# A change to a kernel

A Trainium2 kernel in raw Bass. Each change is traced through the code before it is run; then its result is given, and at the end why.

## The inputs

From the reference program:

~~~python
D_MODEL = 1024
BATCH = 1
SEQ = 256
DEPTH = 1
CHUNK = 64
N_HEADS_A = 4
HEAD_DIM_A = 64
WIDTH_A = N_HEADS_A * 2 * HEAD_DIM_A
Q_BLOCK = 128
N_HEADS_B = 8
HEAD_DIM_B = 64
WIDTH_B = N_HEADS_B * HEAD_DIM_B
N_PREV_CHUNKS = 8
REL_CLIP = 128
IN_COLS = 3 * WIDTH_A + 3 * WIDTH_B + 2 * D_MODEL
N_EXPERTS = 32
TOP_K = 4
D_FF = 1024
SWIGLU_ALPHA = 1.702
SWIGLU_LIMIT = 7.0
EXPERT_BLOCK = 128
DEEPNORM_ALPHA = (2 * DEPTH) ** 0.25
DEEPNORM_BETA = (8 * DEPTH) ** -0.25
LN_EPS = 1e-5
DEPTH_2 = 2
CONV_DIM = D_MODEL // 2
CONV_WIDTH = 3
HG_HEADS = 4
HG_DK = 128
HG_DV = (D_MODEL // 2) // HG_HEADS
HG_FDIM = HG_HEADS * HG_DK
HG_WIDTH = HG_HEADS * HG_DV
SB_HEADS = 16
SB_HEAD_DIM = D_MODEL // SB_HEADS
SB_WIDTH = SB_HEADS * SB_HEAD_DIM
D_FF_2 = 4 * D_MODEL
N_EVEN = (DEPTH_2 + 1) // 2
N_ODD = DEPTH_2 // 2
AB_IN = 3 * CONV_DIM + 2 * HG_FDIM + 2 * HG_WIDTH
AB_MIX = CONV_DIM + HG_WIDTH
EPS = 1e-6
_drawn_inputs = setup_inputs
def setup_inputs(seed=0):
    out = dict(first_inputs(seed))
    for name, value in second_inputs(seed + 1).items():
        if name != "x":
            out[name + "_2"] = value
    return out
def setup_inputs(seed=0):
    import zlib
    import numpy as np
    out = dict(_drawn_inputs(seed))
    spreads = {}
    factors = {'b_gate': 8.0,
     'lambda_q1': 24.707,
     'lambda_k1': 3.845,
     'lambda_q2': 4.682,
     'lambda_k2': 6.963,
     'subln_w': 5.234,
     'rel_bias': 8.0,
     'w_branch_b': 2.9,
     'b_router': 8.0,
     'b_exp_in': 8.0,
     'b_exp_out': 8.0,
     'norm_mix_2': 4.687,
     'norm_mlp_2': 23.16,
     'hg_norm_2': 64.0,
     'lb_logits_2': 7.597,
     'q_norm_2': 200.0,
     'k_norm_2': 200.0,
     'w_qkv_2': 8.0,
     'w_out_c_2': 8.0}
    for name, (base, spread) in spreads.items():
        noise = np.random.default_rng([zlib.crc32(name.encode()), seed]).standard_normal(out[name].shape)
        drawn = base * np.exp(spread * noise) if base else spread * noise
        out[name] = __import__('jax').numpy.asarray(drawn.astype(out[name].dtype))
    for name, factor in factors.items():
        out[name] = (out[name] * factor).astype(out[name].dtype)
    return out
~~~

## The kernel

This version passes the check below. Parts that the changes do not touch are left out, as marked.

~~~python
import math
from contextlib import ExitStack
import concourse.bass as bass
import concourse.mybir as mybir
F32 = mybir.dt.float32
F32R = mybir.dt.float32r
I32 = mybir.dt.int32
ALU = mybir.AluOpType
ACT = mybir.ActivationFunctionType
AX = mybir.AxisListType.X
ds = bass.ds
P = 128
D = 1024
S = 256
TT = S // P
KT = D // P
COLS = 512
CK = 4
RING = 4
AHEAD = 2
LOADED = AHEAD + RING
# ... lines 22 to 26 left out
HA, DA = 4, 64
HB = 8
# ... lines 29 to 32 left out
E = 32
TOPK = 4
# ... lines 35 to 38 left out
        self.nc, self.ctx, self.dram = nc, ctx, dram
        self.chunk = 0
        self.chain = 0
        self.parts = 0
    def sb(self, name, shape, dt=F32, ctx=None):
        return (ctx or self.ctx).enter_context(self.nc.sbuf_tensor(name, shape, dt))
    def sem(self, name):
        return self.ctx.enter_context(self.nc.semaphore(name))
# ... lines 47 to 83 left out
def make(nc, ctx, dram):
# ... lines 85 to 88 left out
        c.xth = c.sb("xth", [P, KT, S], F32R, ctx=early)
        c.xtl = c.sb("xtl", [P, KT, S], F32R, ctx=early)
# ... lines 91 to 97 left out
    c.psum = ctx.enter_context(nc.psum_tensor("banks", [P, 8, COLS], F32))
    c.bank = [c.psum[:, b, :] for b in range(8)]
    c.arrived = [c.sem(f"arrived{s}") for s in range(RING)]
    c.high_ready = c.sem("high_ready")
    c.low_ready = c.sem("low_ready")
# ... lines 103 to 109 left out
    c.silu = c.sb("silu_c", [P, KT, PANELS - 1 + GROUP])
    c.fold = c.sb("fold", [P, GROUP])
    c.summed = c.sem("mod_summed")
    c.folded = c.sem("mod_folded")
    c.mod_rows = nc.dram_tensor("mod_rows", [2 * PANELS, COLS], F32).ap()
# ... lines 115 to 122 left out
def load_chunk(c, sp, n, slot, src, whole=False):
    if not isinstance(n, int) or n >= RING:
        sp.wait_ge(c.used if whole else c.low_ready, n - RING + 1)
    sp.dma_start(c.raw[:, slot], src).then_inc(c.arrived[slot], 16)
# ... lines 127 to 138 left out
def split_low_half(c, dve, n, h, done):
    rows = slice(h * CK // 2, (h + 1) * CK // 2)
# ... lines 141 to 143 left out
def multiply_by_tiles(c, pe, n, k0, first_banks, last_banks, xh=None, xl=None):
    xh, xl = xh or c.xth, xl or c.xtl
    for m in range(TT):
        toks = slice(m * P, m * P + P)
        for chunk, banks in ((n, first_banks), (n + 1, last_banks)):
            pe.wait_ge(c.low_ready, chunk + 1)
            for k in range(CK):
                for j, (x, w) in enumerate(((xh, c.wh), (xh, c.wl), (xl, c.wh))):
                    mm = pe.matmul(banks[m][:, :], x[:, k0 + k, toks], w[:, chunk % RING, k], start=False,
                                   stop=k == CK - 1 and j == 2, skip_group_check=True)
            mm.then_inc(c.tile_used if m == 0 else c.used, 1)
def multiply_rows(c, pe, n, slot, k0, banks, first, last, xh=None, xl=None, long=False, turn=None,
# ... lines 156 to 158 left out
    for k in ks:
        if turn is not None and k % 2 == 0:
            pe.wait_ge(c.xl_ready, turn + (k0 + k) // 2 + 1)
        for m in range(len(banks)):
            toks = slice(m * P, m * P + P)
            for j, (x, w) in enumerate(((xh, c.wh), (xh, c.wl), (xl, c.wh))):
                mm = pe.matmul(banks[m][:, :], x[:, k0 + k, toks], w[:, slot, k],
                               start=first and k == 0 and j == 0, stop=last and k == CK - 1 and j == 2,
                               skip_group_check=long)
    if ks[-1] == CK - 1:
        mm.then_inc(c.used, 1)
def multiply_tile(c, pe, n, slot, k0, bank, m, first, done=None, last=True, turn=None):
    pe.wait_ge(c.low_ready, n + 1)
    toks = slice(m * P, m * P + P)
    for k in range(CK):
        if turn is not None and k % 2 == 0:
            pe.wait_ge(c.xl_ready, turn + FOR_ROWS.index((m, (k0 + k) // 2)) + 1)
        for j, (x, w) in enumerate(((c.xth, c.wh), (c.xth, c.wl), (c.xtl, c.wh))):
            mm = pe.matmul(bank[:, :], x[:, k0 + k, toks], w[:, slot, k], start=first and k == 0 and j == 0,
# ... lines 178 to 180 left out
def multiply_cols(c, pe, n, slot, k0, banks, first, last, xh=None, xl=None, turn=None, ready=(1, 2, 3, 4), half=None):
    xh, xl = xh or c.xth, xl or c.xtl
    pe.wait_ge(half or c.low_ready, 1 if half else n + 1)
    for k in range(CK):
# ... lines 185 to 188 left out
        for b in range(COLS // P):
            out = banks[b // 2][:, (b % 2) * S:(b % 2) * S + S]
            cols = slice(b * P, b * P + P)
            for j, (w, x) in enumerate(((c.wh, xh), (c.wh, xl), (c.wl, xh))):
                mm = pe.matmul(out, w[:, slot, k, cols], x[:, k0 + k, :],
# ... lines 194 to 196 left out
def linked(c, dve, ins):
    c.chain += 1
    ins.then_inc(c.vec_step, 1)
    dve.wait_ge(c.vec_step, c.chain)
# ... lines 201 to 205 left out
def layer_norm_dve(c, dve, v, x, gain, shift):
# ... lines 207 to 215 left out
    for m in range(TT):
        last = dve.scalar_tensor_tensor(x[:, m], x[:, m], c.mv[:, m, 0:1], gain, ALU.subtract, ALU.mult)
    linked(c, dve, last)
    dve.wait_ge(c.rs_ready, v + 1)
    for m in range(TT):
        last = dve.scalar_tensor_tensor(x[:, m], x[:, m], c.rs[:, m:m + 1], shift, ALU.mult, ALU.add)
    linked(c, dve, last)
def turn_pe(c, pe, v, x, banks, kt=KT):
# ... lines 224 to 229 left out
def turn_columns_pe(c, pe, x, at, banks, kt=4):
# ... lines 231 to 236 left out
def turn_act(c, act, v, banks, kt=KT, at=0):
# ... lines 238 to 241 left out
def turn_dve(c, dve, v, banks, kt=KT, at=0):
    for b in range(kt // 2):
        dve.wait_ge(c.xh_ready, v + b + 1)
        part = slice(at + 2 * b, at + 2 * b + 2)
        dve.tensor_tensor(c.xtl[:, part, :], banks[b][:, :].rearrange("p (k s) -> p k s", k=2),
                          c.xth[:, part, :].bitcast(F32), ALU.subtract).then_inc(c.xl_ready, 1)
def turned_all(c, pe, v, kt=KT):
    pe.wait_ge(c.xl_ready, v + kt // 2)
PANEL = 2
PANELS = 6 * D // COLS
GIVEN = 8
GIVEN_IN = (0, 0, 0, 0, 1, 1, 2, 1, 2, 1)
class ModPart:
    def __init__(self, c, layer, first, count, bank, rows, sums, name):
        self.layer, self.first, self.count, self.bank = layer, first, count, bank
        self.chunks = PANEL * count
        self.W = c.chunk
        c.parts += 1
        self.stored = 16 * c.parts
        self.number = c.parts
        self.sums = sums
        self.rows = rows
        self.loaded = c.sem(name + "bias_loaded")
        self.done = c.sem(name + "done")
        self.early = 0
        self.given = 0
    def number_of(self, j):
        return self.W + j - self.early
def ada_source(c, layer, j):
    return rows_cols(c.dram["ada_w_2"][layer], j % 2 * 512, j // 2 * COLS)
GROUP = 32
def mod_chunk(c, pe, part, j):
    if j >= part.chunks:
        return
    n = part.number_of(j)
    pe.wait_ge(c.arrived[n % RING], (n // RING + 1) * 16)
    mod_product(c, pe, part, j, c.raw[:, n % RING]).then_inc(c.used, 1)
def keep_busy(c, pe, bank, count):
    for _ in range(count):
        pe.matmul(bank[:, 0:P], c.ident[:, :], c.ident[:, :], start=True, stop=True, skip_group_check=True)
def mod_product(c, pe, part, j, rows):
    p, h = j // PANEL, j % PANEL
    for k in range(CK):
        mm = pe.matmul(c.bank[part.bank][k * GROUP:k * GROUP + GROUP, :],
# ... lines 286 to 289 left out
def mod_sums_dve(c, dve, part):
    dve.wait_ge(c.used, part.W + part.chunks - part.early)
    dve.tensor_copy(part.sums, c.bank[part.bank]).then_inc(c.summed, 1)
def mod_fold_pe(c, pe, part):
    pe.wait_ge(c.summed, part.number)
    pe.matmul(c.bank[part.bank][0:GROUP, :], c.fold[:, :], part.sums, start=True, stop=True
              ).then_inc(c.folded, 1)
def mod_passed(c, eng, split_ready, part):
    eng.wait_ge(c.used, part.W + part.chunks - part.early)
    eng.sem_inc(split_ready, part.chunks - part.early)
def mod_bias_load(c, act, part):
    lo = part.first * COLS
    act.dma_start(part.rows, c.dram["ada_b_2"][part.layer, lo:lo + part.count * COLS].rearrange(
        "(j n) -> j n", n=COLS)).then_inc(part.loaded, 16)
def mod_bias_dve(c, dve, part):
    dve.wait_ge(c.folded, part.number)
    dve.wait_ge(part.loaded, 16)
    dve.tensor_tensor(part.rows, c.bank[part.bank][0:part.count, :], part.rows, ALU.add).then_inc(part.done, 1)
def mod_turn_pe(c, pe, part, n):
    pe.wait_ge(part.done, 1)
# ... lines 310 to 320 left out
def mod_store_act(c, act, part):
    act.wait_ge(part.done, 1)
    row = part.layer * PANELS + part.first
    act.dma_start(c.mod_rows[row:row + part.count, :], part.rows).then_inc(c.mod_stored, 16)
# ... lines 325 to 329 left out
def phase_in(c):
    nc, d = c.nc, c.dram
    W = c.chunk
    panels = 10
    after = panels * 2
# ... lines 335 to 338 left out
    c.subln = c.sb("subln", [P, 128], ctx=c.mix)
    c.lam = c.sb("lam", [P, 4], ctx=c.mix)
# ... lines 341 to 347 stand in the diff
    x_loaded = [c.sem(f"x_loaded{m}") for m in range(TT)]
    bias_loaded = c.sem("bias_loaded")
# ... lines 350 to 358 left out
    cols_turned = c.sem("in_cols_turned")
    evacuated = c.sem("in_evacuated")
# ... lines 361 to 369 stand in the diff
        return sum(GIVEN_IN[0:p + 1])
    with ExitStack() as local, nc.Block() as block:
        with ExitStack() as early:
            given_rows = [c.sb("given0", [P, CK, COLS], ctx=early)]
            given_rows.append(c.sb("given1", [P, CK, COLS], ctx=early))
# ... lines 375 to 384 left out
        def _(sp):
# ... lines 386 to 408 left out
            for n in range(LOADED, after + RING):
                if n % 2 == 0 and n // 2 - 2 < panels:
                    p = n // 2 - 2
                    for i in range(given_last(p - 1), given_last(p)):
# ... lines 413 to 416 left out
                        else:
                            sp.wait_ge(c.given_taken, i - 1)
                        sp.dma_start(given_rows[i % 2][:, :, :], ada_source(c, 0, i)).then_inc(given_loaded[i % 2], 16)
# ... lines 420 to 424 left out
        def _(pool):
# ... lines 426 to 430 left out
            def done(ins):
# ... lines 432 to 435 left out
            pool.memset(c.silu[:, :, :], 0.0).then_inc(silu_zero, 1)
            pool.memset(selector, 0.0).then_inc(silu_zero, 1)
# ... lines 438 to 501 left out
        def _(dve):
# ... lines 503 to 531 left out
            def given_chunk(i):
# ... lines 533 to 540 left out
                for k in range(CK):
                    scale = c.silu[:, h * CK + k, PANELS - 1:PANELS]
# ... lines 543 to 550 left out
            for p in range(panels):
# ... lines 552 to 580 left out
                for b in range(2):
# ... lines 582 to 588 left out
                    else:
                        g = slice((p - 6) * COLS, (p - 5) * COLS)
                        last = dve.tensor_tensor(c.gates[:, b, g], banks[b][:, :], c.gates[:, TT - 1, g], ALU.add)
# ... lines 592 to 623 left out
ATTENDED = 2 * HA + HB
def load_first(c, sp, n):
    layer, e, which = first_chunks()[n]
# ... lines 627 to 631 left out
    units = ATTENDED
# ... lines 633 to 636 left out
    weighed = c.unit_weighed = c.sem("weighed")
# ... lines 638 to 640 left out
    kept = c.unit_kept = c.sem("kept")
# ... lines 642 to 646 left out
    block = c.block
# ... lines 648 to 654 left out
        total = c.sb("total", [P, 2, 2], ctx=local)
# ... lines 656 to 659 left out
        part = c.first_part = ModPart(c, 0, 0, FIRST_MOD, 7, c.acts[0:FIRST_MOD, :, :].rearrange("p k s -> p (k s)"), a[:, 0].rearrange("p j s -> p (j s)"), "mod0a_")
        part.early = part.given = GIVEN
        W, after = part.W, part.chunks - GIVEN
        @block.sync
        def _(sp):
            wa, wb = d["w_branch_a"][0], d["w_branch_b"][0]
            for n in range(RING, after):
                load_chunk(c, sp, W + n, n % RING, ada_source(c, 0, GIVEN + n), True)
            for n in range(after, after + 4):
                load_chunk(c, sp, W + n, n % RING, rows_cols((wb, wa)[(n - after) // 2], 0, n % 2 * COLS), True)
            sp.wait_ge(maxed, units)
            load_first(c, sp, 1)
            for n in range(after + 4, after + LOADED):
                load_chunk(c, sp, W + n, n % RING, rows_cols(d["w_out"][0], 0, n % 2 * COLS))
                if n == after + 4:
                    sp.wait_ge(kept, units)
                    load_first(c, sp, 0)
            for j, name in enumerate(("ln1_g", "ln1_b")):
                sp.dma_start(norm[:, j, :], d[name][0].partition_broadcast(P)).then_inc(c.ln_loaded, 16)
# ... lines 679 to 855 left out
    c.place = c.sb("place", [P, TT, PASSES, E], ctx=c.moe)
    c.place_of = c.place[:, :, :, :].rearrange("p m b e -> p m (b e)")
def phase_merge(c):
    nc, d = c.nc, c.dram
    W = c.chunk
    after = 8
# ... lines 862 to 876 left out
    block = c.block
    half_used = c.sem("half_used")
    first = c.first_part
    with ExitStack() as local:
# ... lines 881 to 887 left out
        before = c.sb("before", [P, P], ctx=local)
        ones = c.sb("ones", [P, P], ctx=local)
        number = c.sb("number", [P, E], ctx=local)
# ... lines 891 to 894 left out
        gate = c.sb("gate", [P, TT, TOPK], ctx=local)
# ... lines 896 to 901 left out
        def _(sp):
            for n in range(LOADED, after):
                load_chunk(c, sp, W + n, n % RING, rows_cols(w_out, 512, n % 2 * COLS))
            sp.wait_ge(c.mod_stored, first.stored)
            sp.wait_ge(c.mod_turned, 1)
            sp.wait_ge(merged, 4)
            load_first(c, sp, 2)
            for j in range(2):
                sp.wait_ge(c.low_ready, W + after - RING + 2 * j + 2)
                load_first(c, sp, 7 + j)
            for j in range(2):
                sp.wait_ge(c.used, W + after - RING + 2 * j + 2)
                load_first(c, sp, 3 + 2 * j)
                load_first(c, sp, 4 + 2 * j)
            load_first(c, sp, 9)
        @block.gpsimd
        def _(pool):
            pool.wait_ge(c.folded, 1)
            pool.memset(ones[:, :], 1.0).then_inc(tri_step, 1)
            pool.wait_ge(tri_step, 1)
            pool.affine_select(out=before[:, :], in_=ones[:, :], compare_op=ALU.is_gt, fill=0.0, base=0,
                               pattern=[[1, P]], channel_multiplier=-1).then_inc(tri_step, 1)
            pool.wait_ge(tri_step, 2)
            pool.iota(number[:, :], pattern=[[1, E]], base=0, channel_multiplier=0,
                      allow_small_or_imprecise_dtypes=True).then_inc(tri_step, 1)
            pool.iota(c.slot_number[:, :], pattern=[[0, 2], [1, CAP]], base=1, channel_multiplier=0,
                      allow_small_or_imprecise_dtypes=True).then_inc(tri_step, 1)
# ... lines 929 to 1046 left out
        def weights_dve(dve):
# ... lines 1048 to 1052 left out
            for m in range(TT):
                last = dve.tensor_tensor(hit[:, m], hit[:, m], gate[:, m].unsqueeze(2).to_broadcast([P, TOPK, E]),
# ... lines 1055 to 1131 left out
HALF = 64
# ... lines 1133 to 1141 left out
        def sem(signal):
            return c.sem("item_" + signal)
# ... lines 1144 to 1147 left out
        self.weighed = sem("weighed")
# ... lines 1149 to 1176 left out
        bank = c.bank[hid_banks(c, par) + g]
# ... lines 1178 to 1290 left out
def order_of(more, later=True):
# ... lines 1292 to 1300 left out
def phase_experts(c):
    nc, d = c.nc, c.dram
    W = c.chunk
# ... lines 1304 to 1311 left out
    c.weighed = c.sb("weighed", [P, TT, SLOTS], ctx=c.exp)
# ... lines 1313 to 1334 left out
    block = c.block
# ... lines 1336 to 1340 left out
    with ExitStack() as local:
# ... lines 1342 to 1427 left out
        def _(pe):
# ... lines 1429 to 1446 left out
            for m, h, rows in groups:
                pe.matmul(c.bank[2 * m + h], weight_t[rows], bias_out[rows], start=True, stop=False,
                          skip_group_check=True)
# ... lines 1450 to 1493 left out
def spill_bodies(c):
# ... lines 1495 to 1498 left out
    def items(eng, name, body):
        count = eng.alloc_register("spill_seq_" + name)
# ... lines 1501 to 1580 left out
def make_second(c):
    c.gate = c.sb("gate_rows", [P, 2, D], ctx=c.two)
    c.diag = c.sb("diag", [P, TT, P], ctx=c.two)
    c.ht = c.sb("ht", [P, KT, S], ctx=c.two)
    c.gain_cols = c.sb("gain_cols", [P, KT], ctx=c.two)
# ... lines 1586 to 1591 stand in the diff
    c.tile_used = c.sem("tile_used")
    c.tiles = 0
# ... lines 1594 to 1600 left out
def norm_apply_dve(c, dve, v, m, source, gain, shift):
    linked(c, dve, dve.scalar_tensor_tensor(c.x[:, m].rearrange("p (h n) -> p h n", h=2), source, c.mv[:, m, 0:1],
                                            gain.rearrange("p (h n) -> p h n", h=2), ALU.subtract, ALU.mult))
# ... lines 1604 to 1617 left out
    dve.tensor_scalar(c.diag[:, m, :], c.ident[:, :], c.rs[:, m:m + 1], None, ALU.mult).then_inc(c.h_ready, 1)
SCAN_MOD = 4
# ... lines 1620 to 1627 stand in the diff
    for name, count in SECOND:
        if k < count:
# ... lines 1630 to 1636 stand in the diff
                return rows_cols(c.dram[name][0], k % 2 * 512, AB_ORDER[k // 2] * COLS)
            if name in ("out_c_first", "out_c_last"):
                return rows_cols(c.dram["w_out_c_2"][0], 0 if name == "out_c_first" else 512, k * COLS)
            if name == "w_out_ab_2":
                return rows_cols(c.dram[name][0], k // 2 * 512, k % 2 * COLS)
            return rows_cols(c.dram[name][0], k % 2 * 512, k // 2 * COLS)
        k -= count
def taken_whole(c, n):
    k = n - c.second
    for name, count in SECOND:
        if k < count:
# ... lines 1648 to 1654 left out
def load_static(c, sp, first, end):
    for n in range(c.chunk + first, c.chunk + end):
        load_chunk(c, sp, n, n % RING, static_source(c, n), taken_whole(c, n - RING))
# ... lines 1658 to 1680 left out
def chunks(t):
    flat = t.rearrange("p h s -> p (h s)") if len(t.shape) == 3 else t
    return flat.rearrange("p (h c s) -> p h c s", h=HG, c=CH)
def bounds_first_dve(c, dve):
    linked(c, dve, dve.tensor_tensor(c.tail[:, :], c.lb_in[:, 0], c.lb_in[:, 1], ALU.max))
    linked(c, dve, dve.tensor_tensor(c.tail[:, :], c.tail[:, :], c.lb_in[:, 2], ALU.max))
    dve.tensor_tensor(c.lb[:, :, :], c.lb_in[:, :, :], c.tail[:, :].unsqueeze(1).to_broadcast([P, 3, HG]),
                      ALU.subtract).then_inc(c.lb_step, 1)
# ... lines 1689 to 1729 left out
def phase_project_ab(c):
    nc, d = c.nc, c.dram
    W = c.chunk
# ... lines 1733 to 1741 left out
    panels = 7
# ... lines 1743 to 1767 left out
    mod_rows = c.sb("mod1a_rows", [SCAN_MOD, COLS], ctx=cm)
    part = c.scan_part = ModPart(c, 1, 0, SCAN_MOD, 7, mod_rows[:, :], c.kk[1][:, 0:2].rearrange("p h s -> p (h s)"),
                                 "mod1a_")
    part.early = BEFORE
    part.W = c.chunk + 2 * panels
# ... lines 1773 to 1777 left out
    block = c.block
    if True:
        @block.sync
        def _(sp):
            for n in range(BEFORE):
                if n % 2 == 0:
                    sp.wait_ge(ring.used, free(EXPERT_SLOTS - 5 + n // 2))
                sp.dma_start(gap[:, n], ada_source(c, 1, n)).then_inc(gap_loaded[n // 2], 16)
                if n == 0:
                    for j, name in enumerate(("ln2_g", "ln2_b")):
                        sp.dma_start(c.ln2[:, j, :], d[name][0].partition_broadcast(P)).then_inc(c.ln2_loaded, 16)
            for n in range(RING):
                if n % 2 == 0:
                    sp.wait_ge(ring.used, free(EXPERT_SLOTS - 1 - RING // 2 + n // 2))
                load_chunk(c, sp, W + n, (W + n) % RING, static_source(c, W + n))
            spill_sp(sp)
            sp.wait_ge(c.moe_summed, 2)
            sp.wait_ge(c.mod_stored, c.first_part.stored)
            gate_load(c, sp, 0)
            load_static(c, sp, RING, 2 * panels + RING)
        @block.gpsimd
        def _(pool):
            pool.wait_ge(c.moe_summed, 2)
            steps = 0
            def done(x):
# ... lines 1803 to 1876 left out
        def _(dve):
# ... lines 1878 to 1902 left out
            for p in range(panels):
# ... lines 1904 to 1924 left out
                for b in range(2):
# ... lines 1926 to 1930 left out
                    elif p == 2:
                        last = dve.tensor_tensor(c.ac[:, tiles, :], wide, c.ac[:, tiles, :], ALU.mult)
# ... lines 1933 to 1936 left out
                    else:
                        last = dve.tensor_tensor(outs[p][:, b, :], bank, outs[p][:, b, :], ALU.mult)
                last.then_inc(evacuated, 1)
                if p == 2:
# ... lines 1941 to 1945 left out
                    for back in (1, 2):
                        for k in range(4):
                            last = dve.scalar_tensor_tensor(c.ya[:, k, back:S], c.ac[:, k, 0:S - back],
# ... lines 1949 to 1974 left out
def phase_recur(c):
    nc, d = c.nc, c.dram
    W = c.chunk + PANEL * SCAN_MOD - BEFORE
    levels = len(WIDTHS)
    masked = c.sem("masked")
    summed = c.sem("summed")
# ... lines 1981 to 1983 left out
    block = c.block
    with ExitStack() as local:
        qq, kk, key = c.qq, c.kk, c.key
        kk0, kk1 = kk
        part = c.scan_part
        sq = c.sb("hsq", [P, TT, HG], ctx=local)
        @block.sync
        def _(sp):
            load_static(c, sp, RING, part.chunks - BEFORE + 4 + LOADED)
            sp.wait_ge(c.mod_stored, part.stored)
        @block.gpsimd
        def _(pool):
            for l in range(3, levels - 1):
                span_dve(c, pool, l)
        @block.scalar
        def _(act):
# ... lines 2000 to 2014 left out
            for h in range(HG):
                act.wait_ge(c.turned, 24 + h // 2 + 1)
                x = act.activation(c.xth[:, 4 + h, :], c.bank[4 + h // 2][:, h % 2 * S:h % 2 * S + S], ACT.Copy,
                                   scale=c.hnorm[:, h:h + 1])
# ... lines 2019 to 2025 left out
        def _(dve):
# ... lines 2027 to 2064 left out
            for m in range(TT):
                for h in range(HG):
                    head = slice(h * P, h * P + P)
                    last = dve.scalar_tensor_tensor(c.v[:, m, head], c.bank[4 + m][:, head], sq[:, m, h:h + 1],
# ... lines 2069 to 2087 left out
        def _(pe):
            def pairs(l):
# ... lines 2090 to 2094 left out
                for m in range(TT if l < levels - 1 else 1):
                    for h in range(HG):
                        m2 = m if l < levels - 1 else 1
                        mm = pe.matmul(c.bank[2 * (l % 2) + m][:, h * P:h * P + P], k[:, h, m * P:m * P + P],
                                       q[:, h, m2 * P:m2 * P + P], start=True, stop=True)
                mm.then_inc(c.paired, 1)
            def sums(l):
                pe.wait_ge(masked, l + 1)
                for m in range(TT if l < levels - 1 else 1):
                    for h in range(HG):
                        m2 = m if l < levels - 1 else 1
                        mm = pe.matmul(c.bank[4 + m2][:, h * P:h * P + P],
                                       c.h[:, l - levels + 2, (m * HG + h) * P:(m * HG + h + 1) * P],
                                       c.v[:, m, h * P:h * P + P], start=l < levels - 1 and h == 0, stop=True,
                                       skip_group_check=True)
# ... lines 2110 to 2126 left out
    c.chunk = W + 4
# ... lines 2128 to 2148 left out
        self.turn, self.order, self.lead, self.banks = turn, order, lead, banks
        self.layer, self.j = layer, j
# ... lines 2151 to 2170 left out
        part, toks = slice(2 * b, 2 * b + 2), slice(m * P, m * P + P)
# ... lines 2172 to 2208 left out
                                      (c.bank[1], c.bank[4], c.bank[5], c.bank[6])), 0, 0)
def qkv_entry(c):
# ... lines 2211 to 2216 stand in the diff
    c.square_ready = c.sem("square_ready")
    c.act_ready = c.sem("act_ready")
def phase_mlp(c, layer):
    nc, d = c.nc, c.dram
    W = c.chunk
    last_phase = layer == 1
    done = layer * 2 * QUARTERS
    entry = mlp_entry(c, layer)
    n_chunks = QUARTERS * QUARTER
    block = c.block
    with ExitStack() as local:
        c.h = c.sb(f"h_mlp{layer}", [P, TT, D], ctx=local)
        relu = c.sb(f"relu{layer}", [P, 2, CK, S], ctx=local)
# ... lines 2230 to 2235 stand in the diff
        def _(sp):
# ... lines 2237 to 2250 stand in the diff
            def quarter(i, more):
                def high_of(j):
                    if j < QUARTER or more:
                        split_high(c, act, i * QUARTER + (W + j), i * (QUARTER // RING) + ((W + j) // RING + 1),
                                   (W + j) % RING)
                for p in range(2):
                    high_of(2 * p + 2)
                    high_of(2 * p + 3)
                    act.wait_ge(c.used, i * QUARTER + (W + 2 * p + 2))
                    act.wait_ge(c.act_ready, i * 2 + (done + p + 1))
                    act.activation(relu[:, p], panel_banks(p), ACT.Relu).then_inc(c.relu_ready, 1)
                    act.wait_ge(c.relu_ready, i * 2 + (done + p + 3))
                    act.activation(ah[:, CK * p:CK * p + CK, :], relu[:, p], ACT.Square).then_inc(c.act_high, 1)
                for j in range(6, 10):
                    high_of(j)
            with act.Fori(0, QUARTERS - 1) as i:
                quarter(i, True)
            quarter(QUARTERS - 1, not last_phase)
            if not last_phase:
                norm_act(c, act, 1, c.h, qkv_entry(c))
        @block.vector
        def _(dve):
            dve.sem_inc(c.act_ready, 2) if layer == 0 else None
            def quarter(i, more):
                def low_of(j):
                    if j < QUARTER or more:
                        split_low(c, dve, i * QUARTER + (W + j), (W + j) % RING)
# ... lines 2278 to 2283 stand in the diff
                    dve.wait_ge(c.square_ready, i * 2 + (done + p + 1))
                    dve.wait_ge(c.act_high, i * 2 + (done + p + 1))
                    part = slice(CK * p, CK * p + CK)
                    dve.tensor_tensor(al[:, part, :], square[:, :, :], ah[:, part, :].bitcast(F32), ALU.subtract
# ... lines 2288 to 2295 stand in the diff
                add_early_tile_dve(c, dve, banks, c.gate[:, 1])
                for h in range(2):
                    dve.wait_ge(c.used, W + n_chunks - 1 + h)
                    gate_add_dve(c, dve, 1, h, banks[h][1], c.gate[:, 1])
            else:
                gain_dve(c, dve, 1, 0)
                add_tiles_dve(c, dve, 1, W + n_chunks, banks, c.gate[:, 1], qkv_entry(c))
        @block.tensor
        def _(pe):
            for m in range(TT):
                scale_turn_tile_pe(c, pe, entry, TT + 2 * TT * layer, m)
            def quarter(i, first, last):
                for p in range(2):
                    pe.wait_ge(c.relu_ready, i * 2 + (done + p + 1))
                    for h in range(2):
                        j = 2 * p + h
                        multiply_cols(c, pe, i * QUARTER + (W + j), (W + j) % RING, h * CK,
                                      c.bank[4 + 2 * p:6 + 2 * p], h == 0, h == 1,
                                      turn=entry.turn if first and p == 0 else None, ready=BOTH_TILES)
                for h in range(2):
                    pe.wait_ge(c.act_ready, i * 2 + (done + h + 3))
                    for p in range(2):
                        j = 4 + 2 * h + p
                        if not (last and h == 1):
                            multiply_rows(c, pe, i * QUARTER + (W + j), (W + j) % RING, h * CK,
                                          (c.bank[p], c.bank[2 + p]), first and h == 0, False, ah, al, True)
                if last:
                    multiply_by_tiles(c, pe, i * QUARTER + (W + QUARTER - 2), CK, (c.bank[0], c.bank[2]),
                                      (c.bank[1], c.bank[3]), ah, al)
            quarter(0, True, False)
            with pe.Fori(1, QUARTERS - 1) as i:
                quarter(i, False, False)
            quarter(QUARTERS - 1, False, True)
    c.chunk += n_chunks
SB = 16
SD = D // SB
def phase_qkv(c):
    nc, d = c.nc, c.dram
    W = c.chunk
    panels = 6
    gains_loaded = c.sem("gains_loaded")
    evacuated = c.qkv_evacuated = c.sem("qkv_evacuated")
# ... lines 2338 to 2344 stand in the diff
    c.v16 = c.sb("v16", [P, TT, D], ctx=cm)
    c.qt = c.sb("qt", [P, KT, S], ctx=cm)
    c.kt = c.sb("kt", [P, KT, S], ctx=cm)
    c.start = c.sb("start_sb", [P, S], ctx=cm)
    block = c.block
    with ExitStack() as local:
        c.h = c.sb("h_qkv", [P, TT, D], ctx=local)
        tokens = c.sb("qk", [P, 2, TT, D], ctx=local)
        gain = c.sb("qk_gain", [P, 2, SD], ctx=local)
        ss = c.sb("head_ss", [P, TT * SB], ctx=local)
        heads = tokens[:, :, :, :].rearrange("p t m (h n) -> p t (m h) n", n=SD)
# ... lines 2356 to 2360 left out
        def _(sp):
            load_static(c, sp, LOADED, 2 * panels + RING)
        @block.gpsimd
        def _(pool):
            pool.wait_ge(c.x_ready, SEEN + 2 * SEEN_EACH)
            pool.memset(c.start[:, :], 0.0).then_inc(started, 1)
            pool.wait_ge(started, 1)
            pool.affine_select(out=c.start[:, :], in_=c.start[:, :], compare_op=ALU.not_equal, fill=1.0, base=P - 1,
                               pattern=[[-1, S]], channel_multiplier=1).then_inc(started, 1)
            pool.wait_ge(started, 2)
        @block.scalar
        def _(act):
            for j, name in enumerate(("q_norm_2", "k_norm_2")):
                act.dma_start(gain[:, j, :], d[name][0].partition_broadcast(P)).then_inc(gains_loaded, 16)
            for p in range(panels):
                for n in split_with(p):
                    high(c, act, W + n)
                if p in (1, 3):
# ... lines 2379 to 2381 left out
                                   ).then_inc(squares, 1)
                    act.wait_ge(head_rv, t + 1)
# ... lines 2384 to 2390 stand in the diff
        @block.vector
        def _(dve):
            for p in range(panels):
                if p == 1:
                    dve.wait_ge(gains_loaded, 32)
                    linked(c, dve, dve.tensor_scalar(gain[:, 0], gain[:, 0], SD ** -0.5, None, ALU.mult))
# ... lines 2397 to 2400 left out
                if p == panels - 1:
# ... lines 2402 to 2421 left out
        def _(pe):
# ... lines 2423 to 2433 left out
            for p in range(panels):
# ... lines 2435 to 2439 left out
                if p in (3, 5):
                    t = p // 2 - 1
                    pe.wait_ge(normed, t + 1)
                    for k in range(KT):
                        if t == 1 and k % 2 == 0:
                            pe.wait_ge(qk_kept, k // 2 + 1)
# ... lines 2446 to 2448 left out
                        if k % 2:
                            x.then_inc(qk_turned, 1)
    c.chunk += 2 * panels
def phase_stick(c):
# ... lines 2453 to 2459 stand in the diff
    swept = c.sem("swept")
    weighed = c.unit_weighed
# ... lines 2462 to 2464 left out
    kept = c.unit_kept
    edge = c.sem("edge")
    o_high = c.sem("o_high")
    first_used = c.sem("out_c_first_used")
    block = c.block
    with ExitStack() as local:
        c.h = c.sb("h_stick", [P, TT, D], ctx=local)
        beta = c.sb("beta", [P, 3, 2, S], ctx=local)
        rest = c.sb("one_minus_beta", [P, 2, 2, S + 1], ctx=local)
# ... lines 2474 to 2488 stand in the diff
            pool.wait_ge(scored, ATTENDED + 1)
            for m in range(TT):
                pool.memset(rest[:, m, :, P * (m + 1):P * (m + 1) + 1], 0.0).then_inc(edge, 1)
        @block.tensor
        def _(pe):
            def scores(u):
# ... lines 2495 to 2497 left out
                for j in range(2):
                    half = slice(j * 64, j * 64 + 64)
                    mm = pe.matmul(c.bank[2 * m + j][:, 0:w], c.qt[half, u // 2, m * P:m * P + P],
                                   c.kt[half, u // 2, 0:w], start=True, stop=True)
                mm.then_inc(scored, 1)
            def flip(u):
                pe.wait_ge(weighed, ATTENDED + u + 1)
                if u >= 2:
                    pe.wait_ge(keyed, ATTENDED + u - 1)
                for j in range(2):
                    for k in range(u % 2 + 1):
                        t = pe.transpose(c.bank[4 + u % 2][:, (2 * j + k) * P:(2 * j + k) * P + P],
# ... lines 2510 to 2522 stand in the diff
            pe.wait_ge(c.qkv_evacuated, 6)
            pe.wait_ge(c.qk_kept, KT // 2 + 1)
            scores(0)
            for u in range(units):
# ... lines 2527 to 2538 stand in the diff
            pe.wait_ge(broken, units - 1)
# ... lines 2540 to 2546 stand in the diff
            first_half(1, 0)
            first_half(1, 1, first_used)
            mod_turn_pe(c, pe, part, 2)
            pe.wait_ge(kept, ATTENDED + units)
            multiply_by_tiles(c, pe, W, CK, c.bank[0:2], c.bank[2:4])
        @block.scalar
        def _(act):
            mod_bias_load(c, act, part)
            def split(u):
                z = c.psum[:, 2 * (u % 2):2 * (u % 2) + 2, 0:width(u)]
                act.wait_ge(scored, ATTENDED + u + 1)
                if u >= 3:
                    act.wait_ge(flipped, ATTENDED + u - 2)
# ... lines 2560 to 2562 left out
                act.activation(rest[:, u % 2, :, 0:width(u)], z, ACT.Sigmoid, scale=-1.0).then_inc(broken, 1)
            def key(u):
                act.wait_ge(flipped, ATTENDED + u + 1)
                if u >= 2:
                    act.wait_ge(mixed, ATTENDED + u - 1)
                w = width(u)
                act.activation(at[:, u % 2].rearrange("p (j k) -> p j k", j=2)[:, :, 0:w],
                               c.bank[4 + u % 2].rearrange("p (j k) -> p j k", j=2)[:, :, 0:w], ACT.Copy
# ... lines 2571 to 2585 stand in the diff
            high(c, act, W + 1)
            act.wait_ge(c.mod_stored, part.stored)
# ... lines 2588 to 2594 left out
        def _(dve):
            dve.wait_ge(edge, TT)
            def weigh(u):
                w = width(u)
                dve.wait_ge(broken, u + 1)
                if u >= 1:
                    dve.wait_ge(weighed, ATTENDED + u)
                for j in range(2):
                    x = dve.tensor_tensor_scan(later[:, j, 0:w][:, ::-1], rest[:, u % 2, j, 1:w + 1][:, ::-1],
                                               c.start[:, S - w:S][:, ::-1], 0.0, ALU.mult, ALU.add)
                x.then_inc(swept, 1)
                dve.wait_ge(swept, u + 1)
                b = beta[:, u % 3, :, 0:w]
# ... lines 2608 to 2624 stand in the diff
            mod_keep_dve(c, dve, part, 2)
            gain_dve(c, dve, 1, 1)
            dve.wait_ge(c.mod_loaded, 64)
            low(c, dve, W + 2)
            add_tiles_dve(c, dve, 2, W + 2, (c.bank[0:2], c.bank[2:4]), c.gate[:, 0], mlp_entry(c, 1))
            low(c, dve, W + 3)
    c.chunk = W + 2
# ... lines 2632 to 2634 left out
    def _(sp):
        seen = SEEN + 3 * SEEN_EACH
        for m in range(TT):
            for h in range(2):
                cols = slice(h * COLS, h * COLS + COLS)
                sp.wait_ge(c.x_ready, seen + 2 * m + h + 1)
                sp.dma_start(out[0, m * P:m * P + P, cols], c.x[:, m, cols]).then_inc(stored, 16)
        sp.wait_ge(stored, 2 * 16 * TT)
# ... lines 2643 to 2688 left out
~~~

## The check

Each version is built for the chip and then run in the instruction-level simulator with its race detector on. The run must end, and the outputs must be finite and agree with the reference within bounds. A version can fail by a data race, a semaphore race, a deadlock, NaN or inf, wrong values, a read of memory that it has not written, or a refusal by the build. The simulator fills memory that was never written with NaN and refuses most reads of bytes that still belong to an earlier tile. The race detector takes semaphore waits and drains, with what follows from them, as order. Queue order serves between TensorE's matmuls and transposes, except in the row-tile case below; on another engine it does not order a compute instruction's write after an earlier compute instruction's read, whatever the distance. It also counts as data races, when nothing orders them, two engines on one PSUM bank and 32-partition quadrant, reads included; two matmuls from different row tiles of one tiling mode into one bank and quadrant; and two Pool instructions in which different Q7 cores both read or both write the same 16 partitions, the cores being counted from each operand's start partition. A wait on an engine's compute instruction covers its earlier compute instructions. Most reads of SBUF or PSUM bytes last written under another tensor's name are refused, padding included.

## Change 1, to the kernel above

~~~diff
--- before.py
+++ after.py
@@ -341,7 +341,7 @@
     prod = c.at[:, 0, 256:256 + 2 * DA].rearrange("p (j n) -> p j n", j=2)
     cv, sig = [c.stats[:, m].rearrange("p a b -> p (a b)")[:, 0:KT] for m in range(TT)]
     c_loaded = c.sem("c_loaded")
-    silu_zero = c.sem("silu_zero")
+    silu_zero = c.silu_zero = c.sem("silu_zero")
     silu_step = c.silu_step = c.sem("silu_step")
     lam_step = c.sem("lam_step")
     rel_rows = nc.dram_tensor("rel_rows", [HB, 512], F32).ap()
@@ -361,9 +361,9 @@
     gates_ready = c.gates_ready = c.sem("gates_ready")
     kinds = "TTNTTNNNNN"
     outs = [c.qka[:, 0], c.qka[:, 1], c.va, c.qkb[:, 0], c.qkb[:, 1], c.vb]
-    given_loaded = [c.sem(f"given_loaded{i}") for i in range(2)]
+    given_loaded = c.given_loaded = [c.sem(f"given_loaded{i}") for i in range(2)]
     c.given_taken = c.sem("given_taken")
-    given_added = c.sem("given_added")
+    given_added = c.given_added = c.sem("given_added")
     selector = c.mod_cols[:, 1, 0:PANELS - 1 + GROUP]
     given_sums = [c.at[:, m] for m in range(2)]
     def given_last(p):
@@ -1586,6 +1586,7 @@
     c.ss = c.sb("ss2", [P, TT], ctx=c.two)
     c.half_ss = c.sb("half_ss", [P, 2, TT], ctx=c.two)
     c.first_ss = c.sb("first_ss", [P, TT], ctx=c.two)
+    c.selector = c.sb("late_selector", [P, STICK_MOD - 1 + GROUP], ctx=c.two)
     c.x_ready = c.sem("x_ready")
     c.squared = c.sem("squared")
     c.h_ready = c.sem("h2_ready")
@@ -1620,8 +1621,9 @@
 STICK_MOD = PANELS - SCAN_MOD
 MOD_LEVELS = (0, 1, 2, 3, 6, 7)
 BEFORE = 2
+LATE = 16
 SECOND = (("w_in_ab_2", 14), ("mod1c", PANEL * SCAN_MOD - BEFORE), ("w_out_ab_2", 4), ("mlp0", 32),
-          ("w_qkv_2", 12), ("out_c_first", 2), ("mod1b", PANEL * STICK_MOD), ("out_c_last", 2), ("mlp1", 32))
+          ("w_qkv_2", 12), ("out_c_first", 2), ("mod1b", PANEL * STICK_MOD - LATE), ("out_c_last", 2), ("mlp1", 32))
 AB_ORDER = (0, 1, 2, 3, 4, 6, 5)
 def static_source(c, n):
     k = n - c.second
@@ -1630,7 +1632,7 @@
             if name == "mod1c":
                 return ada_source(c, 1, BEFORE + k)
             if name == "mod1b":
-                return ada_source(c, 1, SCAN_MOD * PANEL + k)
+                return ada_source(c, 1, SCAN_MOD * PANEL + LATE + k)
             if name in ("mlp0", "mlp1"):
                 return mlp_source(c, int(name[3]), k // 8, k % 8)
             if name == "w_in_ab_2":
@@ -2211,6 +2213,38 @@
     return Entry(34, FOR_ROWS, 2, (c.bank[4:8], c.bank[4:8]), 1, 0)
 QUARTERS = 4
 QUARTER = 8
+def late_chunk_dve(c, dve, j):
+    if j >= LATE:
+        return
+    p, h = j // PANEL, j % PANEL
+    dve.wait_ge(c.given_loaded[j % 2], 16 * ((GIVEN + j) // 2 + 1))
+    for k in range(CK):
+        scale, rows, total = c.silu[:, h * CK + k, PANELS - 1:PANELS], c.late_in[:, j % 2, k], c.late_sums[p]
+        if h == 0 and k == 0:
+            x = dve.tensor_scalar(total, rows, scale, None, ALU.mult)
+        else:
+            if k == 0:
+                dve.wait_ge(c.given_taken, GIVEN + j)
+            x = dve.scalar_tensor_tensor(total, rows, scale, total, ALU.mult, ALU.add)
+        if k < CK - 1:
+            linked(c, dve, x)
+    x.then_inc(c.given_taken, 1)
+def late_load(c, sp, j):
+    if j >= LATE:
+        return
+    if j >= 2:
+        sp.wait_ge(c.given_taken, GIVEN + j - 1)
+    sp.dma_start(c.late_in[:, j % 2], ada_source(c, 1, SCAN_MOD * PANEL + j)).then_inc(c.given_loaded[j % 2], 16)
+def late_select_pe(c, pe, part):
+    pe.wait_ge(c.given_taken, GIVEN + LATE)
+    pe.wait_ge(c.silu_zero, 5)
+    panels = LATE // PANEL
+    for p in range(panels):
+        g = p % CK
+        mm = pe.matmul(c.bank[7][g * GROUP:g * GROUP + GROUP, :],
+                       c.selector[:, STICK_MOD - 1 - p:STICK_MOD - 1 - p + GROUP], c.late_sums[p],
+                       start=p < CK, stop=LATE == part.chunks and p >= panels - CK, skip_group_check=True)
+    mm.then_inc(c.given_added, 1)
 def make_mlp(c):
     c.relu_ready = c.sem("relu_ready")
     c.act_high = c.sem("act_high")
@@ -2230,6 +2264,11 @@
         square = c.sb(f"square{layer}", [P, CK, S], ctx=local)
         ah = c.sb(f"act_h{layer}", [P, KT, S], F32R, ctx=local)
         al = c.sb(f"act_l{layer}", [P, KT, S], F32R, ctx=local)
+        if layer == 0:
+            c.late_in = c.sb("late_in", [P, 2, CK, COLS], ctx=local)
+            late = c.sb("late_sums", [P, STICK_MOD - 2, COLS], ctx=local)
+            c.late_sums = [late[:, p] for p in range(STICK_MOD - 2)] + [c.gate[:, 0, h * COLS:h * COLS + COLS]
+                                                                        for h in range(2)]
         def panel_banks(p):
             return c.psum[:, 4 + 2 * p:6 + 2 * p, :].rearrange("q b (k s) -> q (b k) s", k=2)
         @block.sync
@@ -2237,14 +2276,27 @@
             def load(i, q, j):
                 load_chunk(c, sp, i * QUARTER + (W + q * QUARTER + j), (W + j) % RING,
                            mlp_source(c, layer, i + q, j))
-            with sp.Fori(0, QUARTERS - 1) as i:
-                for j in range(LOADED, QUARTER):
-                    load(i, 0, j)
-                for j in range(LOADED):
-                    load(i, 1, j)
-            for n in range(n_chunks - QUARTER + LOADED, n_chunks + LOADED):
-                if not last_phase or n < n_chunks:
+            if last_phase:
+                with sp.Fori(0, QUARTERS - 1) as i:
+                    for j in range(LOADED, QUARTER):
+                        load(i, 0, j)
+                    for j in range(LOADED):
+                        load(i, 1, j)
+                for n in range(n_chunks - QUARTER + LOADED, n_chunks):
                     load_chunk(c, sp, W + n, (W + n) % RING, static_source(c, W + n))
+                return
+            late_load(c, sp, 0)
+            late_load(c, sp, 1)
+            for n in range(LOADED, n_chunks + LOADED):
+                load_chunk(c, sp, W + n, (W + n) % RING, static_source(c, W + n))
+                for late in {7: (2, 3), 1: (-1,), 3: (0,), 5: (1,)}.get(n % QUARTER, ()):
+                    late_load(c, sp, 5 * (n // QUARTER) + late)
+        @block.gpsimd
+        def _(pool):
+            if layer == 0:
+                pool.memset(c.selector[:, :], 0.0).then_inc(c.silu_zero, 1)
+                pool.wait_ge(c.silu_zero, 4)
+                pool.memset(c.selector[:, STICK_MOD - 1:STICK_MOD], 1.0).then_inc(c.silu_zero, 1)
         @block.scalar
         def _(act):
             act.sem_inc(c.relu_ready, 2) if layer == 0 else None
@@ -2278,6 +2330,9 @@
                 for p in range(2):
                     low_of(2 * p + 2)
                     low_of(2 * p + 3)
+                    for late in ((0, 1), (2,))[p]:
+                        if not last_phase:
+                            late_chunk_dve(c, dve, 5 * i + late)
                     dve.wait_ge(c.relu_ready, i * 2 + (done + p + 3))
                     dve.wait_ge(c.act_ready, i * 2 + (done + p + 2))
                     dve.tensor_tensor(square[:, :, :], relu[:, p], relu[:, p], ALU.mult).then_inc(c.square_ready, 1)
@@ -2288,8 +2343,14 @@
                                       ).then_inc(c.act_ready, 1)
                 for j in range(6, 10):
                     low_of(j)
-            with dve.Fori(0, QUARTERS - 1) as i:
-                quarter(i, True)
+                    if not last_phase and j % 2:
+                        late_chunk_dve(c, dve, 5 * i + 3 + j // 9)
+            if last_phase:
+                with dve.Fori(0, QUARTERS - 1) as i:
+                    quarter(i, True)
+            else:
+                for i in range(QUARTERS - 1):
+                    quarter(i, True)
             quarter(QUARTERS - 1, not last_phase)
             banks = (c.bank[0], c.bank[2]), (c.bank[1], c.bank[3])
             if last_phase:
@@ -2338,7 +2399,7 @@
     squares = c.sem("head_squares")
     head_rv, head_rs = c.sem("head_rv"), c.sem("head_rs")
     normed = c.sem("head_normed")
-    qk_turned = c.sem("qk_turned")
+    qk_turned = c.qk_turned = c.sem("qk_turned")
     qk_kept = c.qk_kept = c.sem("qk_kept")
     started = c.sem("start_step")
     cm = c.sbctx
@@ -2384,7 +2445,7 @@
                     act.activation(ss[:, :], ss[:, :], ACT.Sqrt).then_inc(head_rs, 1)
                 if p in (3, 5):
                     t = p // 2 - 1
-                    for b in range(4):
+                    for b in range(4) if t == 0 else (0, 1, 3):
                         act.wait_ge(qk_turned, 4 * t + b + 1)
                         act.activation((c.qt, c.kt)[t][:, 2 * b:2 * b + 2, :],
                                        c.bank[4 + b].rearrange("p (k s) -> p k s", k=2), ACT.Copy).then_inc(qk_kept, 1)
@@ -2453,7 +2514,7 @@
     nc, d = c.nc, c.dram
     A = c.chunk
     c.chunk += 2
-    W = c.chunk + PANEL * STICK_MOD
+    W = c.chunk + PANEL * STICK_MOD - LATE
     units = SB
     scored = c.unit_scored
     broken = c.sem("broken")
@@ -2474,15 +2535,16 @@
         later = c.sb("later", [P, 2, S], ctx=local)
         at = c.sb("weights_t", [P, 2, 512], ctx=local)
         mod_rows = c.sb("mod1b_rows", [STICK_MOD, COLS], ctx=local)
-        part = ModPart(c, 1, SCAN_MOD, STICK_MOD, 7, mod_rows[:, :], later[:, :, :].rearrange("p j s -> p (j s)"), "mod1b_")
+        part = ModPart(c, 1, SCAN_MOD, STICK_MOD, 4, mod_rows[:, :], c.late_sums[0], "mod1b_")
         def width(u):
             return P * (u % 2 + 1)
-        mixture = c.bank[6][:, 0:P]
+        def mixture(u):
+            return c.bank[6 + u % 2][:, 0:P]
         def place(t, u):
             return t[:, u // 2, u % 2 * P:u % 2 * P + P]
         @block.sync
         def _(sp):
-            load_static(c, sp, RING - 2, part.chunks + 2 + LOADED)
+            load_static(c, sp, RING - 2, part.chunks - LATE + 2 + LOADED)
             sp.wait_ge(c.mod_stored, part.stored)
         @block.gpsimd
         def _(pool):
@@ -2510,13 +2572,17 @@
                                          beta[:, u % 3, j, k * P:k * P + P], c.ident[:, :])
                 t.then_inc(flipped, 1)
             def mix(u):
+                if u >= 2:
+                    pe.wait_ge(kept, ATTENDED + u - 1)
+                if u == 1:
+                    pe.wait_ge(part.done, 1)
+                if u < units - 2:
+                    keep_busy(c, pe, c.bank[6 + u % 2], 1)
                 pe.wait_ge(keyed, ATTENDED + u + 1)
-                if u >= 1:
-                    pe.wait_ge(kept, ATTENDED + u)
                 for k in range(u % 2 + 1):
                     for j in range(2):
                         v0 = (u // 2 * 2 + j) * SD
-                        mm = pe.matmul(mixture[j * SD:j * SD + SD], c.v16[:, k, v0:v0 + SD],
+                        mm = pe.matmul(mixture(u)[j * SD:j * SD + SD], c.v16[:, k, v0:v0 + SD],
                                        at[:, u % 2, (2 * j + k) * P:(2 * j + k) * P + P],
                                        start=k == 0, stop=k == u % 2, skip_group_check=True)
                 mm.then_inc(mixed, 1)
@@ -2527,12 +2593,19 @@
                 if u + 1 < units:
                     scores(u + 1)
                 if u == 0:
+                    pe.wait_ge(c.qk_kept, KT // 2 + 3)
+                    late_select_pe(c, pe, part)
+                if u == 2:
                     pe.wait_ge(c.qk_kept, KT)
-                mod_chunk(c, pe, part, u)
+                if u == 1:
+                    keep_busy(c, pe, c.bank[5], 4)
                 if u >= 2:
                     mix(u - 2)
                 if u >= 1:
                     flip(u - 1)
+                if u == 1:
+                    pe.wait_ge(c.summed, part.number)
+                    pe.matmul(c.bank[7][0:GROUP, :], c.fold[:, :], part.sums, start=True, stop=True).then_inc(c.folded, 1)
             def first_half(p, m, done=None):
                 multiply_tile(c, pe, A + p, (A + p) % RING, 0, c.bank[2 * p + m], m, True, done, last=False)
             pe.wait_ge(kept, ATTENDED + units // 2)
@@ -2540,7 +2613,6 @@
             first_half(0, 0)
             mix(units - 2)
             flip(units - 1)
-            mod_fold_pe(c, pe, part)
             first_half(0, 1, first_used)
             mix(units - 1)
             pe.wait_ge(broken, units)
@@ -2571,15 +2643,17 @@
                                ).then_inc(keyed, 1)
             def keep_high(u):
                 act.wait_ge(mixed, ATTENDED + u + 1)
-                act.activation(place(c.xth, u), mixture, ACT.Copy).then_inc(o_high, 1)
+                act.activation(place(c.xth, u), mixture(u), ACT.Copy).then_inc(o_high, 1)
             for u in range(units + 1):
                 if u < units:
                     split(u)
+                if u == 0:
+                    act.activation(c.kt[:, 4:6, :], c.bank[6].rearrange("p (k s) -> p k s", k=2), ACT.Copy
+                                   ).then_inc(c.qk_kept, 1)
                 if u >= 2:
                     keep_high(u - 2)
                 if u >= 1:
                     key(u - 1)
-            mod_passed(c, act, c.high_ready, part)
             mod_store_act(c, act, part)
             high(c, act, W)
             keep_high(units - 1)
@@ -2608,17 +2682,19 @@
                 dve.tensor_tensor(b, b, later[:, :, 0:w], ALU.mult).then_inc(weighed, 1)
             def keep_low(u):
                 dve.wait_ge(o_high, u + 1)
-                dve.tensor_tensor(place(c.xtl, u), mixture, place(c.xth, u).bitcast(F32), ALU.subtract
+                dve.tensor_tensor(place(c.xtl, u), mixture(u), place(c.xth, u).bitcast(F32), ALU.subtract
                                   ).then_inc(kept, 1)
+            dve.wait_ge(c.given_added, GIVEN // PANEL + 1)
+            dve.tensor_copy(part.sums, c.bank[7]).then_inc(c.summed, 1)
             for u in range(units):
                 weigh(u)
+                if u == 0:
+                    dve.wait_ge(c.folded, part.number)
+                    dve.wait_ge(part.loaded, 16)
+                    dve.tensor_tensor(part.rows, c.bank[7][0:part.count, :], part.rows, ALU.add).then_inc(part.done, 1)
                 if u >= 2:
                     keep_low(u - 2)
-            mod_passed(c, dve, c.low_ready, part)
-            dve.wait_ge(weighed, ATTENDED + units)
-            mod_sums_dve(c, dve, part)
             keep_low(units - 2)
-            mod_bias_dve(c, dve, part)
             low(c, dve, W)
             keep_low(units - 1)
             low(c, dve, W + 1)
~~~

### Trace

1. Hunks in order.
- 341, 361: `silu_zero`, `given_loaded`, `given_added` also kept on `c`.
- 1586: new `c.selector`, [P, 39] (STICK_MOD = 12 - 4 = 8).
- 1620, 1630: `LATE = 16`, so "mod1b" has 16 - 16 = 0 ring chunks.
- 2211: `late_chunk_dve`, `late_load`, `late_select_pe`.
- 2230: in layer 0, `late_in` (16 KiB), `late_sums` (12 KiB), and two sums in `c.gate[:, 0]`.
- 2237: SP unrolled for layer 0 with late loads; Pool builds the selector.
- 2278, 2288: late chunks in an unrolled DVE loop.
- 2338, 2384: the copy of bank 6 into `c.kt` leaves phase_qkv.
- 2453, 2474: W smaller by 16; part on bank 4, sums in `late_sums[0]`; mixtures alternate banks 6 and 7.
- 2510 to 2608: mod sums move to the start of phase_stick, with `keep_busy`; the old sums, folds and `mod_passed` go.

2. Does every late chunk come once, in order? DVE quarter i takes 5i, 5i+1 (p=0), 5i+2 (p=1), 5i+3 after j=7 and 5i+4 after j=9. For i=0 that is 0..4, for i=2 it is 10..14, for i=3 only 15; 16 and above return. SP issues 0, 1, then at n=7: 2, 3; n=9: 4; 11: 5; 13: 6; 15: 7, 8; and so on to n=25: 14, n=27: 15. The orders agree.

3. Do the counts fit? Eight earlier loads over two slots leave each `given_loaded` at 64. Chunk 0 waits 16*(8//2+1) = 80, chunk 15 waits 16*(23//2+1) = 192 = 64 + 8*16. `given_taken` starts at GIVEN = 8, as its earlier waits `i - 1` suggest. Load j waits 8+j-1, which is chunk j-2 done, so one slot never has two loads in flight. Chunk j odd waits 8+j before adding to `total`; other steps go through `linked`. `linked` raises a Python counter, hence the unrolled DVE loop; layer 1 calls no late chunk inside its `Fori`.

4. Can SP and DVE lock? Late 2 stands behind load 7, which needs low 3, and late 0 done; DVE does low 2, low 3, late 0, late 1 first. Late 4 stands behind load 9 (low 5) and late 2; DVE reaches it after low 9. Middle trip: late 8 stands behind load 15 (low 11) and late 6; DVE has done low 13, late 7 and low 15. Last: late 15 stands behind load 27 (low 23) and late 13; DVE reaches it after low 27. No cycle.

5. Are the unrolled ring loads the same chunks? `range(6, 38)` with `static_source` gives mlp0 6..31, then w_qkv 0..5. In phase_stick, W = A+2; phase_qkv's loads end at A+3 = W+1, and the new range `RING - 2` to `0 + 2 + 6` gives W+2..W+7, mlp1 0..5. The removed `mod_passed` advanced the ready counts by 16, exactly the number by which W fell, and 16 is a multiple of RING, so slots stay. The lines that raise `used` for the first halves are left out, but the former wait at `part.W + 16` implies W before the mod chunks' own 16 counts.

6. Do `late_sums` survive phase_qkv and phase_stick after their scope closes? In mlp0's local stack: h 8, relu 8, square 4, ah 8, al 8, late_in 16, so late_sums stands at 52 KiB to 64 KiB. phase_qkv: v16, qt, kt 24, start 1, h 8, qk 16, gain 0.5, ss 128 bytes: 49.625 KiB. phase_stick: 25 + 8 + 6 + 4112 bytes + 2 + 4 + 2 = about 51.02 KiB. From the same base both stop short of 52, so no other name is written over those bytes. That the base is not higher rests on left-out lines. `gain` falls in late_in's bytes, but its ACT load follows `norm_act`, which follows DVE's final adds.

7. Does `gate[:, 0]` collide? Chunks 12..15 write it in mlp0, whose own adds use `gate[:, 1]`. Its next load is in left-out ACT lines behind `act.wait_ge(c.mod_stored, part.stored)`. That store waits `part.done`, hence the fold and the selector matmuls. Ordered. Earlier readers are the previous phase's DVE adds, with many waits between.

8. Does the selection compute the right rows? Window 7-p..39-p puts the selector's column of ones at output row p. Group g = p%4; p<4 starts and p+4 adds in the same quadrant. The Trainium skill's PSUM page gives the zero region as bank times written quadrants, so the four groups do not clear each other. All 32 rows of each quadrant are written, so DVE's copy of bank 7 reads no stale partition. The fold then adds the groups as before. Pool's increments take `silu_zero` to 4 and 5 if phase_in ends at 3: silu, selector zero and, left out, the one. `given_added` 5 fits four earlier panels.

9. Bank 7 and the deferred copy. ACT takes b=0, 1, 3 (`qk_kept` 5, 6, 7), the last wait being `qk_turned` 8, which covers b=2 also. In phase_stick it copies bank 6 into kt[4:6], giving 8. PE waits 7 before writing bank 7 and bank 5, and 8 before mix(0) writes bank 6. scores(3), issued before that wait, reads kt index 1; index 4 is first read at scores(8). Closed by the two waits.

10. Start order. PE: scores(0), scores(1), selection; DVE waits `given_added`, copies to `late_sums[0]`, weigh(0), then waits `folded`. PE at u=1: scores(2), keep_busy on bank 5, flip(0), needing only weigh(0), then the fold after `summed`. DVE then adds the bias and raises `part.done`, which mix(1) at u=3 needs before bank 7. No cycle. DVE's reads of bank 7 each lie between PE writes closed by `summed`, `folded` and `part.done`.

11. Mixtures. mix(u) now waits `kept` ATTENDED+u-1, which is keep_low(u-2), the last reader of the same bank; keep_high(u-2) precedes it through `o_high`. `at[:, u % 2]` is guarded by key's wait on `mixed`. keep_busy uses full rows, as the mix matmuls do, so no row tile differs, and start=k==0 overwrites its result. At the end mix(14) and mix(15) need keep_low(12) and keep_low(13), both in DVE's loop.

12. Does bank 4 suit `mod_turn_pe`? flip(14) was its last writer, and mix(14) waits key(14), its reader. mixture(15) is in bank 7 and first_half in banks 0..3, so bank 4 is idle. This closes.

13. Is there room, and are first writes safe? mlp0 grows by 28 KiB; the full total cannot be formed, since most allocations are left out. Putting two sums in gate rows suggests a layout fitted to the limit. The first late_in DMA follows SP's load of mlp chunk 5, which waits for mlp chunk 1's low split, late in phase_recur on DVE; the line's place is left out.

14. No fault is found in the printed lines. The riskiest access is the selector matmul's read of `late_sums` after its scope; the 51.02 KiB against 52 KiB sum closes it, and `pe.wait_ge(c.given_taken, GIVEN + LATE)` orders it. Total space and the reuse of phase_recur's bytes remain as unseen risks. The forecast is a pass.

Verdict before the run: it passes the check (chance of passing: 73 in 100).

### Result

The version passed the check.

## Why change 1 passed

A near version failed with a data race:

~~~text
PsumBankConflict: PSUM bank conflict (core 0): PE WRITE(banks) and the earlier Activation READ(banks) both use PSUM bank 6, partitions 0-31, and nothing orders them: the earlier instruction is Activation instruction #467 and engine PE is only synchronized with Activation instructions through #466.
Prior Instruction I-10702 : ACT Activation out=[dt.float32@kt_set+1024:[[2048, 128], [1, 512]]] in=[dt.float32@banks_set+3072:[[4096, 128], [1, 512]], 0, 1, 0] func=ActivationFunctionType.Copy  update:S[qk_kept]++1
[cut]
~~~

From that version to this one (the hunks that bear on the fault; 5 others are left out):

~~~diff
--- before.py
+++ after.py
@@ -2586,5 +2588,4 @@
                 mm.then_inc(mixed, 1)
             pe.wait_ge(c.qkv_evacuated, 6)
-            spare = c.bank[6][:, 2 * P:3 * P]
             pe.wait_ge(c.qk_kept, KT // 2 + 1)
             scores(0)
@@ -2597,8 +2598,6 @@
                 if u == 2:
                     pe.wait_ge(c.qk_kept, KT)
-                if u < 2:
-                    keep_busy(c, pe, spare, (0, 4)[u])
-                else:
-                    keep_busy(c, pe, spare, 1)
+                if u == 1:
+                    keep_busy(c, pe, c.bank[5], 4)
                 if u >= 2:
                     mix(u - 2)
~~~

The place that could most easily have broken is PSUM bank 6 at the start of phase_stick. The change drops b=2 from ACT's copies in phase_qkv, so bank 6 reaches `c.kt[:, 4:6, :]` only after ACT's split(0), as the increment that brings `qk_kept` to KT = 8. At u=0 PE waits only for `KT // 2 + 3` = 7. `pe.wait_ge(c.qk_kept, KT)` comes at u=2.

Between those waits this version touches no bank 6: at u=1 it runs `keep_busy(c, pe, c.bank[5], 4)`. Bank 5's copy is covered by the wait for 7, and mix(0), with its own `keep_busy` into bank 6, follows the wait for 8.

In the near version `spare` was `c.bank[6][:, 2 * P:3 * P]`, and `keep_busy(c, pe, spare, (0, 4)[u])` wrote it four times at u=1. The message names PE's write against Activation #467, the copy that updates `qk_kept`, with PE synchronized only through #466. The printed lines leave only that u=1 write.

The deciding rule is the PSUM page's: guard by bank and quadrant, since TensorE writing against a ScalarE read there raises an error on trn2. Here the columns overlap as well: the copy reads all 512 columns of bank 6, and `spare` is columns 256 to 383 of them. The near version was not run on a chip.

The trace in hindsight. The forecast was right. Step 9 decided it: "PE waits 7 before writing bank 7 and bank 5, and 8 before mix(0) writes bank 6", and the near version, which also waits for 8 at u=2, wrote bank 6 before that wait. Step 14 ranked `late_sums` as the riskiest instead; its 51.02 KiB against 52 KiB recounts correctly. Steps 5, 6, 7, 8 and 13 leaned on left-out lines: the `used` counts, the stack base, the gate load, the third `silu_zero` increment and the total space. The pass settles these for the build and simulator.

To carry over. When a PSUM bank's last copy is moved later, check every matmul into that bank, filler matmuls into spare columns included, against the wait that counts that copy.
